# A change to a kernel

A Trainium2 kernel in raw Bass. Each change is traced through the code before it is run; then its result is given, and at the end why.

## The inputs

From the reference program:

~~~python
D_MODEL = 1024
BATCH = 1
SEQ = 128
DEPTH = 1
DEC_BATCH = 1
DEC_SEQ = 512
PAST_LEN = 128
GRID_W = 64
HR = 4
DK_R = 128
DV_R = 128
RET_CHUNK = 64
HG = 4
DK_G = 64
DV_G = 128
GATE_RANK = 16
GLA_TAU = 16.0
GLA_CHUNK = 16
MIX_W = HR * DV_R + HG * DV_G
IN_SIZES = (HR * DK_R, HR * DK_R, HR * DV_R, HR * DV_R,
            HG * DK_G, HG * DK_G, HG * DV_G, HG * DV_G,
            GATE_RANK, GATE_RANK)
IN_COLS = sum(IN_SIZES)
N_GROUPS = 4
EXPERTS_PER_GROUP = 8
N_EXPERTS = N_GROUPS * EXPERTS_PER_GROUP
TOP_K_INNER = 2
D_EXPERT = 256
ROPE_BASE = 10000.0
EPS = 1e-6
kernel_name = 'hybrid_retention_gla_hmoe_diffusion_step'
~~~

The reference program's inputs, by name, type and shape:

~~~text
x_prompt: float32 [1, 128, 1024]
x_sample: float32 [1, 512, 1024]
state_ret_fwd: float32 [1, 1, 4, 128, 128]
state_ret_bwd: float32 [1, 1, 4, 128, 128]
state_gla_fwd: float32 [1, 1, 4, 64, 128]
state_gla_bwd: float32 [1, 1, 4, 64, 128]
c: float32 [1, 1024]
c_ctx: float32 [1024]
w_ada: float32 [1, 1024, 6144]
b_ada: float32 [1, 6144]
norm1_w: float32 [1, 1024]
w_in: float32 [1, 1024, 3616]
ret_decay_fwd: float32 [1, 4]
ret_decay_bwd: float32 [1, 4]
ret_norm_w: float32 [1, 512]
gla_gate_w_fwd: float32 [1, 16, 256]
gla_gate_b_fwd: float32 [1, 256]
gla_gate_w_bwd: float32 [1, 16, 256]
gla_gate_b_bwd: float32 [1, 256]
gla_norm_w: float32 [1, 512]
w_out: float32 [1, 1024, 1024]
norm2_w: float32 [1, 1024]
router_group_w: float32 [1, 1024, 4]
router_group_b: float32 [1, 4]
router_expert_w: float32 [1, 1024, 32]
router_expert_b: float32 [1, 32]
expert_w_gate: float32 [1, 32, 1024, 256]
expert_w_up: float32 [1, 32, 1024, 256]
expert_w_down: float32 [1, 32, 256, 1024]
final_norm_w: float32 [1024]
~~~

## The kernel

This version passes the check below. Parts that the changes do not touch are left out, as marked.

~~~python
from contextlib import ExitStack
import concourse.bass as bass
from concourse import mybir
P = 128
D = 1024
KC = D // P
N_LAT = 512
N_CTX = 128
T = N_LAT + N_CTX
TILES = T // P
CTX = TILES - 1
LT = N_LAT // P
HEADS = 4
GLA_DK = 64
GRID_W = 64
RANK = 16
NE = 32
NG = 4
EPG = NE // NG
DE = 256
FC = DE // P
SLOTS = 64
MAX_OVER = 19
BLOCKS = NE + MAX_OVER
EPS = 1e-6
ITEM = 256
UNIT = KC * ITEM
RING = 4
STRIP = N_LAT + N_LAT - P
LEVELS = [64, 32, 16, 8, 4, 2, 1]
LEV_TILES = [(0, 2), (2, 4), (4, 5)]
IN_COLS = 3616
IN_ITEMS = [("gq", 2048, 256), ("gk", 2304, 256), ("glr", 3584, 32),
# ... lines 34 to 36 left out
IN_BASE = {"gq": 2048, "gk": 2304, "rq": 0, "rk": 512, "gv": 2560, "rv": 1024, "gr": 3072, "rg": 1536, "glr": 3584}
CARRY_AFTER = 12
LEVEL_AFTER = 4
C_IDENT, C_ROT, C_COS, C_SIN, C_MASK = 0, 128, 256, 768, 1280
C_ONES = C_MASK + 7 * P
C_TRI = C_ONES + P
C_IOTA = C_TRI + P
C_TOK = C_IOTA + 64 + 9
C_POS = C_TOK + TILES
C_ONE = C_POS + 2
C_END = C_ONE + 1
R_RELF, R_RELB, R_TF, R_TB = 0, STRIP, 2 * STRIP, 2 * STRIP + N_LAT
R_END = 2 * STRIP + 2 * N_LAT
# ... lines 50 to 52 left out
ALU = mybir.AluOpType
ACT = mybir.ActivationFunctionType
AX = mybir.AxisListType.X
class Steps:
    def __init__(self, sem, order):
        self.sem, self.order, self.n = sem, list(order), 0
    def done(self, ins, key):
        assert self.order[self.n] == key, (self.order[self.n], key)
        self.n += 1
        ins.then_inc(self.sem, 1)
    def wait(self, eng, key):
        eng.wait_ge(self.sem, self.order.index(key) + 1)
def rots_after(i, c):
    seq = [(i, c) for i in range(3, 7) for c in range(2)] + [(7, 0)]
    return seq[seq.index((i, c)) - 1] if (i, c) in seq[1:] else None
def plan_loads():
    loads = [("ada", m, i) for m in range(2) for i in range(4)]
    rest = [("ada", m, i) for m in range(2, 6) for i in range(4)]
    for i in range(len(IN_ITEMS)):
        loads += [("in", i), rest.pop(0)]
    return loads + rest + [("out", n) for n in range(D // ITEM)]
def plan_banks():
    jobs = [("xT", k) for k in range(KC)] + [("xTc", 0), ("xTc", 1)]
    for i, (name, _, w) in enumerate(IN_ITEMS):
        if name in ("gv", "rv"):
            if rots_after(i, 0) is not None:
                jobs.append(("rot", *rots_after(i, 0)))
            jobs += [("v", i, t) for t in range(TILES)]
        else:
            for c in range(max(1, w // P)):
                jobs += [("p", i, c, "lat"), ("p", i, c, "ctx")]
                if rots_after(i, c) is not None:
                    jobs.append(("rot", *rots_after(i, c)))
        if name == "glr":
            jobs += [("z", d, g, part) for d in range(2) for g in range(2) for part in ("lat", "ctx")]
        n = i - LEVEL_AFTER
        if 0 <= n <= len(LEVELS):
            jobs += [("lev", n, m, a) for m in range(len(LEV_TILES)) for a in range(2)]
        if i == CARRY_AFTER + 1:
            jobs += [("kT", d, g) for d in range(2) for g in range(2)]
            jobs += [("gu", d, n) for n in range(4) for d in range(2)]
    jobs += [("modT",)]
    jobs += [job for job, _ in plan_outputs()]
    for t in range(TILES):
        jobs += [("mix", t, n) for n in range(4)]
        if t >= 1:
            jobs += [("hT", t - 1, 0), ("hT", t - 1, 1), ("lg", t - 1)]
    jobs += [("hT", CTX, 0), ("hT", CTX, 1), ("lg", CTX)]
    jobs += [("pos",), ("idx",)]
    return jobs
def plan_outputs():
    order = [("o", "g", "ctx"), ("rs", "ctx"), ("o", "g", 0), ("T", "g", "ctx"), ("rkT",), ("o", "g", 1), ("T", "g", 0),
             ("rst", 0), ("rst", 1), ("o", "g", 2), ("T", "g", 1)] + [("rs", 0, s) for s in range(LT)]
    order += [("o", "g", 3), ("T", "g", 2), ("o", "r", "ctx"), ("T", "g", 3), ("o", "r", 0)]
    for h in range(1, HEADS):
        order += [("rs", h, s) for s in range(LT)] + [("T", "r", "ctx" if h == 1 else h - 2), ("o", "r", h)]
    order += [("T", "r", 2), ("T", "r", 3)]
    return [(job, job[1:] if job[0] in "oT" else None) for job in order]
BLOCKS_OUT = [block for job, block in plan_outputs() if job[0] == "o"]
def build(nc, inp, outs):
# ... lines 113 to 116 left out
    JOBS, LOADS = plan_banks(), plan_loads()
# ... lines 118 to 120 left out
    with ExitStack() as ctx:
        def sb(name, shape, dt=F32):
            return ctx.enter_context(nc.sbuf_tensor(name, shape, dt))
        def sem(name):
            return ctx.enter_context(nc.semaphore(name))
        mod_dram = nc.dram_tensor("mod_rows", (2, 6 * D), F32).ap()
        hn_dram = nc.dram_tensor("hn_rows", (T, D), F32).ap()
        ys_dram = nc.dram_tensor("expert_rows", (BLOCKS * SLOTS, D), F32).ap()
        W = sb("weights", [P, 6 * UNIT])
        X = sb("x_rows", [P, TILES, D])
        H = sb("h_cols", [P, KC * T])
        Q = sb("qkv_gates", [P, 3 * KC * T])
        G = sb("attention", [P, 5 * 4 * T])
        ident = sb("ident", [P, P])
        r_used = [0]
        def rs(*shape):
            n = 1
            for v in shape:
                n *= v
            ap = G[:, 5 * D + r_used[0]:5 * D + r_used[0] + n]
            r_used[0] += n
            return ap if len(shape) == 1 else ap.rearrange("p (a b) -> p a b", a=shape[0]) if len(shape) == 2 else \
                ap.rearrange("p (a b c) -> p a b c", a=shape[0], b=shape[1])
# ... lines 144 to 150 left out
        S = sb("small", [P, 1000])
        at = [0]
        def small(*shape):
            n = 1
            for v in shape:
                n *= v
            ap = S[:, at[0]:at[0] + n]
            at[0] += n
            if len(shape) == 2:
                ap = ap.rearrange("p (a b) -> p a b", a=shape[0])
            if len(shape) == 3:
                ap = ap.rearrange("p (a b c) -> p a b c", a=shape[0], b=shape[1])
            return ap
        ring = [W[:, u * UNIT:(u + 1) * UNIT] for u in range(RING)]
        tail = W[:, RING * UNIT:6 * UNIT]
# ... lines 166 to 169 left out
        wgate = tail[0:2 * RANK, 2688:3200].rearrange("p (d n) -> p d n", d=2)
        ones_s = tail[:, 3200:3328]
        sq = tail[:, 3584:4096].rearrange("p (a b) -> p a b", a=4)
        rstate = tail[:, 0:1024].rearrange("p (d h e) -> p d h e", d=2, h=HEADS)
        kdec = tail[:, 1024:2048].rearrange("p (d h e) -> p d h e", d=2, h=HEADS)
        rsout = tail[:, 2048:3072].rearrange("p (d h e) -> p d h e", d=2, h=HEADS)
        cmask = tail[:, 3072:3584].rearrange("p (h t) -> p h t", h=HEADS)
        hT = H[:, :].rearrange("p (k t) -> p k t", k=KC)
# ... lines 178 to 186 left out
        gqk, cum, lx, lqk = (v.rearrange("p (a g t) -> p a g t", a=2, g=2) for v in (gqk_f, cum_f, lx_f, lqk_f))
# ... lines 188 to 191 left out
        xf = X[:, :, :].rearrange("p t c -> p (t c)")
        strips = xf[:, 0:4 * STRIP].rearrange("p (h x) -> p h x", h=HEADS)
        tft = [xf[:, 4 * STRIP + n * N_LAT:4 * STRIP + (n + 1) * N_LAT] for n in range(2)]
        rel = [Q[:, g0 + 3 * N_LAT + n * STRIP:g0 + 3 * N_LAT + (n + 1) * STRIP] for n in range(2)]
        stmp = [Q[:, g0 + 3 * N_LAT + n * STRIP:g0 + 3 * N_LAT + (n + 1) * STRIP] for n in range(2, 4)]
        qd = [G[:, n * N_LAT:(n + 1) * N_LAT] for n in range(2)]
        qtab = [G[:, (2 + n) * N_LAT:(3 + n) * N_LAT] for n in range(2)]
# ... lines 199 to 225 left out
        cT, cS = small(2, KC), small(2, KC)
        modc, modr = small(64), small(P)
        brow, wrow = small(P), small(P)
        bcol, n1col = small(2, KC), small(KC)
        mcol = small(2 * 2, KC)
        ccol = small(C_END - C_IOTA)
# ... lines 232 to 235 left out
        tot, dec = small(4, TILES), small(4, TILES)
        wcol = small(2, HEADS)
        power = small(TILES)
        st1, st2, st3 = small(4), small(4), small(4)
        rdiff = rs(TILES * (NG + 1))
        oo = rs(TILES, NE)
        oh_slot = rs(2 * TILES, SLOTS)
        oh_block = rs(2 * TILES, BLOCKS)
        bank = [ctx.enter_context(nc.psum_tensor(f"bank{n}", [P, 512], F32)) for n in range(8)]
        mod_ps = bank[7]
        filled = [sem(f"bank{n}_filled") for n in range(NB1)]
        drained = [sem(f"bank{n}_drained") for n in range(NB1)]
        def where(job):
            n = job_at[job]
            return n % NB1, n // NB1
        def bk(job):
            return bank[where(job)[0]]
        def is_filled(eng, job):
            b, turn = where(job)
            eng.wait_ge(filled[b], turn + 1)
        def is_drained(eng, job):
            b, turn = where(job)
            eng.wait_ge(drained[b], turn + 1)
        def drains(ins, job):
            ins.then_inc(drained[where(job)[0]], 1)
        landed = [sem(f"ring{n}_landed") for n in range(RING)]
        ada_used = sem("ada_used")
        s_cond, s_ident, s_tail, s_cols, s_gate, s_row = (
            sem(n) for n in ("cond_landed", "ident_landed", "tables_landed", "columns_landed", "gate_landed", "rows_landed"))
        s_x = [sem(f"x{t}_landed") for t in range(TILES)]
        s_x2 = [sem(f"x{t}_again") for t in range(TILES)]
        s_modw = sem("mod_written")
        s_gs0, s_rc, s_rs0 = sem("gla_states_landed"), sem("strip_inputs_landed"), sem("ret_states_landed")
        s_zero, s_mrow = sem("zeros_written"), sem("mod_rows_landed")
        s_out = sem("outputs_written")
        s_bc, s_rt, s_fin = sem("norm2_rows_landed"), sem("router_landed"), sem("final_rows_landed")
        s_hnw = [sem(f"hn_written{n}") for n in range(2)]
        dve_chain, act_chain, pool_chain = sem("vector_chain"), sem("scalar_chain"), sem("gpsimd_chain")
        NL = len(LEVELS)
        dve_order = ["ms0", "mcol", "hT", "zb", "cum"]
        act_order = ["cS"] + [("ss", t) for t in range(TILES)] + [("xn", t) for t in range(TILES)] + ["lg", "softplus"]
        pool_order = ["rs0"]
        for i in range(len(IN_ITEMS)):
            n = i - LEVEL_AFTER + 1
            if IN_ITEMS[i][0] in ("rq", "rk"):
                pool_order += [("cos", i, c) for c in range(2)]
            if 7 <= i < 7 + HEADS:
                act_order += [("strip", i - 7, d) for d in range(2)]
# ... lines 284 to 291 left out
                pool_order += ["subF", "subB"]
                act_order += ["expF", "expB"]
                dve_order += ["qkF", "qkB"]
        dve_order += ["modc"]
        act_order += ["wcol", ("qtab", 0)]
        pool_order += [("qd", 0)]
        for job, block in plan_outputs():
            n = BLOCKS_OUT.index(block) if block else None
            if job[0] == "o":
                dve_order += [("cen", block)] + ([("on", BLOCKS_OUT[n - 1])] if n else []) + [("ms", block)]
                if block[0] == "r" and block[1] != "ctx" and block[1] < HEADS - 1:
                    act_order += [("qtab", block[1] + 1)]
# ... lines 304 to 320 left out
        pool_s = Steps(sem("gpsimd_steps"), pool_order)
        pool_done = pool_s.done
        def w_src(n):
            load, slot = LOADS[n], ring[n % RING]
            if load[0] == "ada":
                _, m, i = load
                return (w_ada[0].rearrange("(p k) c -> p k c", k=KC)[:, 2 * i:2 * i + 2, m * D:(m + 1) * D],
                        slot.rearrange("p (k c) -> p k c", k=2))
            if load[0] == "in":
                _, c0, w = IN_ITEMS[load[1]]
                return (w_in[0, :, c0:c0 + w].rearrange("(p k) c -> p k c", k=KC),
                        slot[:, 0:KC * w].rearrange("p (k c) -> p k c", k=KC))
            return (w_out[0, :, load[1] * ITEM:(load[1] + 1) * ITEM].rearrange("(k p) c -> p k c", k=KC),
                    slot.rearrange("p (k c) -> p k c", k=KC))
        def load_used(eng, n):
            load = LOADS[n]
            if load[0] == "ada":
                eng.wait_ge(ada_used, len([v for v in LOADS[:n] if v[0] == "ada"]) + 1)
            elif load[0] == "in":
                name, _, w = IN_ITEMS[load[1]]
                is_filled(eng, ("v", load[1], CTX) if name in ("gv", "rv") else ("p", load[1], max(1, w // P) - 1, "ctx"))
            else:
                is_filled(eng, ("mix", CTX, load[1]))
        def load_ready(eng, n):
            eng.wait_ge(landed[n % RING], 16 * (n // RING + 1))
        ex_landed = [sem(f"expert_weights{n}_landed") for n in range(4)]
        xg_landed = [sem(f"tokens{n}_landed") for n in range(4)]
# ... lines 348 to 366 left out
            def load_expert(e, b, s):
                sp.dma_start(exb[b][:, 0:UNIT], ewg_v[bass.ds(e * P, P), :]).then_inc(s, 16)
                sp.dma_start(exb[b][:, UNIT:2 * UNIT], ewu_v[bass.ds(e * P, P), :]).then_inc(s, 16)
                sp.dma_start(exb[b][:, 2 * UNIT:3 * UNIT], ewd_v[bass.ds(e * P, P), :]).then_inc(s, 16)
# ... lines 371 to 400 left out
        def _(pool):
            chain = [0]
            def link(ins):
                chain[0] += 1
                ins.then_inc(pool_chain, 1)
                pool.wait_ge(pool_chain, chain[0])
# ... lines 407 to 417 left out
            for d, v in enumerate((ggwf, ggwb)):
                pool.dma_start(wgate[RANK * d:RANK * (d + 1), d, :], v[0]).then_inc(s_gate, 16)
            link(nc.gpsimd.memset(power, -0.5))
            zero = onorm[0][0:SLOTS].rearrange("p a e -> p (a e)")
            link(nc.gpsimd.memset(zero, 0.0))
            link(nc.gpsimd.memset(wrow, 1.0))
            for cond in range(2):
                r0 = cond * 32
                pool.dma_start(brow[r0:r0 + 32, :], b_ada[0, 2 * D:6 * D].rearrange("(c n) -> c n", n=P)).then_inc(s_mrow, 16)
                pool.dma_start(wrow[r0 + 16:r0 + 24, :], norm2_w[0].rearrange("(c n) -> c n", n=P)).then_inc(s_mrow, 16)
            def root(ap, key, rkey):
                dve.wait(pool, key)
                pool_done(nc.gpsimd.tensor_tensor(ap, ap, power[:, 0:ap.shape[1]], ALU.pow), rkey)
# ... lines 431 to 483 left out
            is_filled(pool, ("gu", 1, 3))
            for d, v in enumerate((srf, srb)):
                pool.dma_start(rstate[:, d], v[0, 0].rearrange("h d e -> d h e")).then_inc(s_rs0, 16)
            is_drained(pool, ("modT",))
            for cond in range(2):
                pool.dma_start(mod_dram[cond:cond + 1, 2 * D:6 * D].rearrange("a (c n) -> (a c) n", n=P),
                               modr[cond * 32:(cond + 1) * 32, :]).then_inc(s_modw, 16)
            def scaled_queries(h):
                act.wait(pool, ("qtab", h))
                if h >= 1:
                    is_filled(pool, ("o", "r", h - 1))
                link(nc.gpsimd.tensor_tensor(qd[0], rqk[:, 0, h, 0:N_LAT], qtab[0], ALU.mult))
                pool_done(nc.gpsimd.tensor_tensor(qd[1], rqk[:, 0, h, 0:N_LAT], qtab[1], ALU.mult), ("qd", h))
            def mod_rows(m, dst):
                for cond in range(2):
                    pool.dma_start(dst[cond], mod_dram[cond:cond + 1, m * D:(m + 1) * D].partition_broadcast(P)).then_inc(s_bc, 16)
            scaled_queries(0)
            for b in BLOCKS_OUT:
                if b[0] == "r" and b[1] != "ctx" and b[1] < HEADS - 1:
                    scaled_queries(b[1] + 1)
                root(st2, ("ms", b), ("rs", b))
                if b == ("r", "ctx"):
                    is_filled(pool, ("o", "g", HEADS - 1))
                    pool.wait_ge(s_modw, 32)
                    mod_rows(2, g1b)
                    mod_rows(3, b2b)
# ... lines 510 to 523 left out
            def gather_block(col, b):
                nc.gpsimd.tensor_copy(idxc[b][:, :], idx[:, col]).then_inc(idxc_set, 1)
            def gather_rows(b, count):
                pool.wait_ge(idxc_set, count)
                pool.sem_inc(gathers_begun, 1)
                pool.indirect_dma_start(xg[b], None, hn_dram[:, :], bass.IndirectOffsetOnAxis(ap=idxc[b][:, :].bitcast(U32), axis=0)
                                        ).then_inc(xg_landed[b], 16)
# ... lines 531 to 566 left out
        def _(sc):
            chain = [0]
            def link(ins):
                chain[0] += 1
                ins.then_inc(act_chain, 1)
                sc.wait_ge(act_chain, chain[0])
# ... lines 573 to 584 left out
            for t in range(TILES):
                sc.wait_ge(s_x[t], 16)
                act.done(f(xn[:, t, :], X[:, t, :], ACT.Square, accum_out=ss[:, t:t + 1]), ("ss", t))
            pool_s.wait(sc, "rs0")
            for t in range(TILES):
                act.done(f(xn[:, t, :].rearrange("p (k j) -> p k j", k=KC), X[:, t, :].rearrange("p (j k) -> p k j", k=KC),
                           ACT.Copy, scale=rstd[:, t:t + 1]), ("xn", t))
            sc.wait_ge(s_cols, 16 * 6)
            link(f(lg, lg, ACT.Exp))
            act.done(f(lg, lg, ACT.Copy, scale=-1.0), "lg")
            for i, (name, _, w) in enumerate(IN_ITEMS):
# ... lines 596 to 673 left out
            def query_tables(h):
                if h == 0:
                    dve.wait(sc, "qkB")
                else:
                    pool_s.wait(sc, ("qd", h - 1))
                link(f(qtab[0], tft[0], ACT.Exp, scale=lg[:, 0, h:h + 1]))
                act.done(f(qtab[1], tft[1], ACT.Exp, scale=lg[:, 1, h:h + 1]), ("qtab", h))
# ... lines 681 to 713 left out
            def turned_tokens(e, n, free):
                sc.wait_ge(xg_turned, e + 1)
                if free is not None:
                    sc.wait_ge(gu_filled, free)
                f(xte[n], bank[n][:, :].rearrange("p (k s) -> p k s", k=KC), ACT.Copy).then_inc(xte_ready, 1)
            def silu(e, n, free):
                sc.wait_ge(gu_filled, e + 1)
                if free is not None:
                    sc.wait_ge(hid_ready, free)
                f(sil[n], bank[2 + n][:, 0:P], ACT.Silu).then_inc(sil_ready, 1)
            def half_rows(e, n, row, written):
                sc.wait_ge(y_filled, e + 1)
                if written is not None:
                    sc.wait_ge(ys_written[n], written)
                f(yb[n][:, 0:512], bank[4 + 2 * n][0:SLOTS, :], ACT.Copy).then_inc(y_half0, 1)
                sc.wait_ge(y_half0, e + 1)
                sc.wait_ge(y_half1, e + 1)
                sc.dma_start(ys_dram[bass.ds(row, SLOTS), :], yb[n]).then_inc(ys_written[n], 16)
            def experts(it, first=False, last=False):
                for b in range(4):
                    e = 4 * it + b
                    if not (last and b == 3):
                        silu(e + 1, (b + 1) % 2, None if first and b == 0 else e)
                        turned_tokens(e + 2, b % 2, e + 1)
                    half_rows(e, b % 2, e * SLOTS, None if first and b < 2 else 32 * it + 16 * (b // 2))
# ... lines 739 to 763 left out
        def _(dv):
            chain = [0]
            def link(ins):
                chain[0] += 1
                ins.then_inc(dve_chain, 1)
                dv.wait_ge(dve_chain, chain[0])
            v = nc.vector
            def mean_square(out, total, n):
                return v.tensor_scalar(out, total, 1.0 / n, EPS, ALU.mult, ALU.add)
            act.wait(dv, ("ss", CTX))
            dve.done(mean_square(rstd, ss, D), "ms0")
            dv.wait_ge(ada_used, 8)
            dv.wait_ge(s_row, 16 * 3)
            dv.wait_ge(s_ident, 32)
            link(v.tensor_tensor(mcol.rearrange("p (m a) k -> p m a k", m=2), mod_ps[:, 0:32].rearrange("p (m a k) -> p m a k", m=2, a=2),
                                 bcol.unsqueeze(2).to_broadcast([P, 2, 2, KC]), ALU.add))
            dve.done(v.scalar_tensor_tensor(mcol[:, 2:4], mcol[:, 2:4], 1.0, n1col.unsqueeze(1).to_broadcast([P, 2, KC]),
                                            ALU.add, ALU.mult), "mcol")
            dve.wait(dv, "mcol")
            for k in range(KC):
                job = ("xT", k)
# ... lines 785 to 807 left out
                            if (m, a) == (0, 0):
                                is_drained(dv, ("lev", n - 1, 2, 1))
                            drains(v.copy_predicated(dst, mask, src), job)
            for i, (name, _, w) in enumerate(IN_ITEMS):
                if name == "glr":
                    dv.wait_ge(s_cols, 16 * 6)
                    for d in range(2):
# ... lines 815 to 832 left out
                    dve.done(v.tensor_tensor(cum[:, 1], cum[:, 1], lqk[:, 1], ALU.subtract), "cum")
# ... lines 834 to 880 left out
                                                        ALU.mult, ALU.add))
                            drains(v.scalar_tensor_tensor(gst[:, d, n, 1], gst[:, d, n - 1, 1], dec[:, 2 * d + 1, t:t + 1],
                                                          src[:, 1], ALU.mult, ALU.add), job)
            dv.wait_ge(ada_used, 24)
            dve.done(v.tensor_copy(modc, mod_ps[:, 64:128]), "modc")
            dv.wait_ge(s_mrow, 16 * 4)
            is_filled(dv, ("modT",))
            link(v.tensor_tensor(modr[0:64, :], bk(("modT",))[0:64, 0:P], brow[0:64, :], ALU.add))
            o = C_ONE - C_IOTA
            drains(v.scalar_tensor_tensor(modr[0:64, :], modr[0:64, :], ccol[0:64, o:o + 1], wrow[0:64, :], ALU.add, ALU.mult), ("modT",))
            def centre(b):
                job, n = ("o", *b), BLOCKS_OUT.index(b)
                is_filled(dv, job)
                if n >= 2:
                    is_filled(dv, ("T", *BLOCKS_OUT[n - 2]))
                src, o = bk(job)[:, :].rearrange("p (a e) -> p a e", a=4), onorm[n % 2][:, :, :]
                if b[0] == "r":
                    link(v.tensor_reduce(st1, src, AX, ALU.add))
                    link(v.tensor_scalar(st1, st1, 1.0 / P, None, ALU.mult))
                    ins = v.tensor_tensor(o, src, st1.unsqueeze(2).to_broadcast([P, 4, P]), ALU.subtract)
                else:
                    ins = v.tensor_copy(o, src)
                dve.done(ins, ("cen", b))
                drains(v.memset(st1[:, 3:4] if b[0] == "g" else st3[:, 3:4], 0.0), job)
            def squares(b):
                act.wait(dv, ("sq", b))
                if BLOCKS_OUT.index(b):
                    dve.wait(dv, ("on", BLOCKS_OUT[BLOCKS_OUT.index(b) - 1]))
                link(v.tensor_reduce(st2, sq, AX, ALU.add))
                dve.done(mean_square(st2, st2, P), ("ms", b))
            def scaled(b):
                pool_s.wait(dv, ("rs", b))
                o = onorm[BLOCKS_OUT.index(b) % 2][:, :, :]
                dve.done(v.tensor_tensor(o, o, st2.unsqueeze(2).to_broadcast([P, 4, P]), ALU.mult), ("on", b))
# ... lines 915 to 927 left out
            dv.wait_ge(s_zero, 32)
            dv.wait_ge(s_out, 32)
            for job, b in plan_outputs():
                if job[0] == "o":
                    n = BLOCKS_OUT.index(b)
                    centre(b)
                    if n:
# ... lines 935 to 994 left out
            def bc(ap, n):
                return ap.unsqueeze(2).to_broadcast([P, ap.shape[1], n])
            def iota(n, rows=TILES):
                return kiota[:, 0:n].unsqueeze(1).to_broadcast([P, rows, n])
            def first_max(x, n):
                m, eq, i = rs(TILES), rs(TILES, n), rs(TILES)
                link(v.tensor_reduce(m, x, AX, ALU.max))
                link(v.tensor_tensor(eq, x, bc(m, n), ALU.is_equal))
                link(v.scalar_tensor_tensor(eq, eq, -100.0, iota(n), ALU.mult, ALU.add))
                link(v.tensor_reduce(i, eq, AX, ALU.min))
                link(v.tensor_scalar(i, i, 100.0, None, ALU.add))
                link(v.tensor_tensor(eq, iota(n), bc(i, n), ALU.is_equal))
                return m, i, eq
# ... lines 1008 to 1087 left out
            def hidden(e, n, free):
                dv.wait_ge(sil_ready, e + 1)
                if free is not None:
                    dv.wait_ge(y_filled, free)
                v.tensor_tensor(hid[n], sil[n].rearrange("p (j s) -> p j s", j=FC),
                                bank[2 + n][:, P:2 * P].rearrange("p (j s) -> p j s", j=FC), ALU.mult).then_inc(hid_ready, 1)
            def half_rows(e, n, written):
                dv.wait_ge(y_filled, e + 1)
                if written is not None:
                    dv.wait_ge(ys_written[n], written)
                v.tensor_copy(yb[n][:, 512:D], bank[5 + 2 * n][0:SLOTS, :]).then_inc(y_half1, 1)
            def experts(it, first=False, last=False):
                for b in range(4):
                    e = 4 * it + b
                    if not (last and b == 3):
                        hidden(e + 1, (b + 1) % 2, None if first and b == 0 else e)
                    half_rows(e, b % 2, None if first and b < 2 else 32 * it + 16 * (b // 2))
# ... lines 1105 to 1117 left out
            def final_rows(t):
                dv.wait_ge(rs3_ready, t + 1)
                v.scalar_tensor_tensor(yo[t], X[:, t, :], rstd[:, t:t + 1], fnb, ALU.mult, ALU.mult).then_inc(yo_ready, 1)
# ... lines 1121 to 1133 left out
        def _(te):
            order = [0]
            def starts(job):
                assert JOBS[order[0]] == job, (JOBS[order[0]], job)
                order[0] += 1
                b, turn = where(job)
                if turn:
                    te.wait_ge(drained[b], turn)
                return bank[b]
            def fills(ins, job):
                ins.then_inc(filled[where(job)[0]], 1)
            mm, tr = nc.tensor.matmul, nc.tensor.transpose
            act.wait(te, "cS")
            mod_cols = mod_ps[:, 0:32].rearrange("p (m a k) -> p m a k", m=2, a=2)
            with te.Fori(0, 2) as m:
                for i in range(4):
                    te.wait_ge(landed[i], 16 * m + 16)
                    w = ring[i].rearrange("p (k c) -> p k c", k=2)
                    for kk in range(2):
                        for k in range(KC):
                            ins = mm(mod_cols[:, bass.ds(m, 1), :, k], w[:, kk, k::KC], cS[:, :, 2 * i + kk].unsqueeze(1),
                                     start=(i == kk == k == 0), stop=(i == 3 and kk == 1), skip_group_check=True)
                    ins.then_inc(ada_used, 1)
            def other_modulations(r):
                n = LOADS.index(("ada", 2 + r // 4, r % 4))
                load_ready(te, n)
                w = ring[n % RING].rearrange("p (k c) -> p k c", k=2)
                o = mod_ps[:, 64:128].rearrange("p (a n) -> p a n", a=2)
                for kk in range(2):
                    for c in range(KC):
                        ch = KC * (r // 4) + c
                        ins = mm(o[:, :, ch], w[:, kk, c * P:(c + 1) * P], cS[:, :, 2 * (r % 4) + kk],
                                 start=(r == kk == c == 0), stop=(r % 4 == 3 and kk == 1), skip_group_check=True)
                ins.then_inc(ada_used, 1)
            te.wait_ge(s_ident, 32)
            act.wait(te, ("xn", CTX))
            for k in range(KC):
                ps = starts(("xT", k))
                for t in range(LT):
                    ins = tr(ps[:, t * P:(t + 1) * P], xn[:, t, k * P:(k + 1) * P], ident[:, :])
                fills(ins, ("xT", k))
            for half in range(2):
                ps = starts(("xTc", half))
                for k in range(4 * half, 4 * half + 4):
                    ins = tr(ps[:, (k % 4) * P:(k % 4 + 1) * P], xn[:, CTX, k * P:(k + 1) * P], ident[:, :])
                fills(ins, ("xTc", half))
            def rotate(i, c):
                job = ("rot", i, c)
                is_drained(te, ("p", i, c, "lat"))
                if (i, c) == (3, 0):
                    te.wait_ge(s_tail, 32)
                ps = starts(job)
                fills(mm(ps[:, :], rot_m, raw[(2 * (i - 3) + c) % 2], start=True, stop=True), job)
            dve.wait(te, "hT")
            for i, (name, _, w) in enumerate(IN_ITEMS):
# ... lines 1189 to 1207 left out
                            fills(ins, ("p", i, c, part))
                        if rots_after(i, c) is not None:
                            rotate(*rots_after(i, c))
                other_modulations(i)
                if name == "glr":
                    te.wait_ge(s_gate, 32)
                    is_drained(te, ("p", i, 0, "ctx"))
# ... lines 1215 to 1256 left out
                                         kTok[:, 4 * d + n, g, GLA_DK * a:GLA_DK * (a + 1)],
                                         vv[:, t, 512 + h * P:512 + (h + 1) * P], start=True, stop=True)
                            fills(ins, job)
            other_modulations(len(IN_ITEMS))
            dve.wait(te, "modc")
            ps = starts(("modT",))
            fills(tr(ps[0:64, 0:P], modc, ident[:, :]), ("modT",))
            for job, b in plan_outputs():
                if job == ("o", "g", 0):
                    te.wait_ge(s_gs0, 32)
                    for d in range(2):
                        is_drained(te, ("gu", d, 3))
# ... lines 1269 to 1275 left out
                if job[0:2] == ("o", "r") and b[1] != "ctx":
                    dve.wait(te, ("rm", b[1]))
                    pool_s.wait(te, ("qd", b[1]))
                ps = starts(job)
                if job[0] == "T":
                    for a in range(4):
                        ins = tr(ps[:, a * P:(a + 1) * P], onorm[BLOCKS_OUT.index(b) % 2][:, a, :], ident[:, :])
                elif job == ("o", "g", "ctx"):
                    for h in range(HEADS):
                        ins = mm(ps[:, h * P:(h + 1) * P], att[:, CTX, h, :], vv[:, CTX, 512 + h * P:512 + (h + 1) * P],
                                 start=True, stop=True)
# ... lines 1287 to 1363 left out
            def turn_tokens(e, n, b, gathered, free):
                te.wait_ge(xg_landed[b], gathered)
                if free is not None:
                    te.wait_ge(xte_ready, free)
                te.sem_inc(turns_begun, 1)
                for k in range(KC):
                    ins = tr(bank[n][:, k * SLOTS:(k + 1) * SLOTS], xg[b][:, k * P:(k + 1) * P], ident[0:SLOTS, 0:SLOTS])
                ins.then_inc(xg_turned, 1)
            def gate_up(e, n, b, free):
                te.wait_ge(xte_ready, e + 1)
                if free is not None:
                    te.wait_ge(hid_ready, free)
                for a, w in enumerate((exg[b], exu[b])):
                    for j in range(FC):
                        o = bank[2 + n][:, (2 * a + j) * SLOTS:(2 * a + j + 1) * SLOTS]
                        for k in range(KC):
                            ins = mm(o, w[:, k, j::FC], xte[n][:, k, :], start=(k == 0), stop=(k == KC - 1))
                ins.then_inc(gu_filled, 1)
            def down(e, n, b, free):
                te.wait_ge(hid_ready, e + 1)
                if free is not None:
                    te.wait_ge(y_half0, free)
                    te.wait_ge(y_half1, free)
                for half in range(2):
                    for j in range(FC):
                        ins = mm(bank[4 + 2 * n + half][0:SLOTS, :], hid[n][:, j, :], exd[b][:, j, half * 512:(half + 1) * 512],
                                 start=(j == 0), stop=(j == FC - 1))
                ins.then_inc(y_filled, 1)
            def experts(it, first=False, last=False):
                for b in range(4):
                    e = 4 * it + b
                    if not (last and b == 3):
                        te.wait_ge(ex_landed[(b + 1) % 4], 48 * it + (48 if b < 3 else 96))
                        gate_up(e + 1, (b + 1) % 2, (b + 1) % 4, None if first and b == 0 else e)
                        turn_tokens(e + 2, b % 2, (b + 2) % 4, 16 * it + (16 if b < 2 else 32), e + 1)
                    down(e, b % 2, b, None if first and b < 2 else e - 1)
# ... lines 1400 to 1426 left out
    half, quarter = P // 2, P // 4
# ... lines 1428 to 1459 left out
_INS = ["x_prompt", "x_sample", "state_ret_fwd", "state_ret_bwd", "state_gla_fwd", "state_gla_bwd", "c", "c_ctx",
# ... lines 1461 to 1464 left out
_OUTS = [(1, N_CTX, D), (1, N_LAT, D), (1, 1, HEADS, P, P), (1, 1, HEADS, P, P), (1, 1, HEADS, GLA_DK, P),
         (1, 1, HEADS, GLA_DK, P)]
def kernel(**inputs):
# ... lines 1468 to 1471 left out
    arrays, ins = {}, []
    given = [(name, np.ascontiguousarray(inputs[name])) for name in _INS]
    for name, a in given + list(zip(("consts", "rconsts"), host_constants())):
        arrays[f"in_{name}"] = a
        ins.append(nc.dram_tensor(f"in_{name}", a.shape, mybir.dt.from_np(a.dtype), kind="ExternalInput").ap())
    outs = [nc.dram_tensor(f"out_{i}", shape, F32, kind="ExternalOutput").ap() for i, shape in enumerate(_OUTS)]
# ... lines 1478 to 1481 left out
~~~

## The check

Each version is built for the chip and then run in the instruction-level simulator with its race detector on. The run must end, and the outputs must be finite and agree with the reference within bounds. A version can fail by a data race, a semaphore race, a deadlock, NaN or inf, wrong values, a read of memory that it has not written, or a refusal by the build. The simulator fills memory that was never written with NaN and refuses most reads of bytes that still belong to an earlier tile. The race detector takes semaphore waits and drains, with what follows from them, as order. Queue order serves between TensorE's matmuls and transposes, except in the row-tile case below; on another engine it does not order a compute instruction's write after an earlier compute instruction's read, whatever the distance. It also counts as data races, when nothing orders them, two engines on one PSUM bank and 32-partition quadrant, reads included; two matmuls from different row tiles of one tiling mode into one bank and quadrant; and two Pool instructions in which different Q7 cores both read or both write the same 16 partitions, the cores being counted from each operand's start partition. A wait on an engine's compute instruction covers its earlier compute instructions. Most reads of SBUF or PSUM bytes last written under another tensor's name are refused, padding included.

## Change 1, to the kernel above

~~~diff
--- before.py
+++ after.py
@@ -65,14 +65,16 @@
 def rots_after(i, c):
     seq = [(i, c) for i in range(3, 7) for c in range(2)] + [(7, 0)]
     return seq[seq.index((i, c)) - 1] if (i, c) in seq[1:] else None
+def rest_after(i):
+    return [0] if i == 0 else [1, 2] if i == 1 else [i + 1]
 def plan_loads():
     loads = [("ada", m, i) for m in range(2) for i in range(4)]
-    rest = [("ada", m, i) for m in range(2, 6) for i in range(4)]
     for i in range(len(IN_ITEMS)):
-        loads += [("in", i), rest.pop(0)]
-    return loads + rest + [("out", n) for n in range(D // ITEM)]
+        loads += [("in", i)] + [("rest", r) for r in rest_after(i)]
+    return loads + [("out", n) for n in range(D // ITEM)]
 def plan_banks():
-    jobs = [("xT", k) for k in range(KC)] + [("xTc", 0), ("xTc", 1)]
+    jobs = [("mr", n) for n in range(4)] + [("xT", 0), ("xT", 1), ("mT",)]
+    jobs += [("xT", k) for k in range(2, KC)] + [("xTc", 0), ("xTc", 1)]
     for i, (name, _, w) in enumerate(IN_ITEMS):
         if name in ("gv", "rv"):
             if rots_after(i, 0) is not None:
@@ -91,7 +93,6 @@
         if i == CARRY_AFTER + 1:
             jobs += [("kT", d, g) for d in range(2) for g in range(2)]
             jobs += [("gu", d, n) for n in range(4) for d in range(2)]
-    jobs += [("modT",)]
     jobs += [job for job, _ in plan_outputs()]
     for t in range(TILES):
         jobs += [("mix", t, n) for n in range(4)]
@@ -101,7 +102,7 @@
     jobs += [("pos",), ("idx",)]
     return jobs
 def plan_outputs():
-    order = [("o", "g", "ctx"), ("rs", "ctx"), ("o", "g", 0), ("T", "g", "ctx"), ("rkT",), ("o", "g", 1), ("T", "g", 0),
+    order = [("o", "g", "ctx"), ("rs", "ctx"), ("o", "g", 0), ("T", "g", "ctx"), ("rkT",), ("o", "g", 1), ("T", "g", 0), ("modT",),
              ("rst", 0), ("rst", 1), ("o", "g", 2), ("T", "g", 1)] + [("rs", 0, s) for s in range(LT)]
     order += [("o", "g", 3), ("T", "g", 2), ("o", "r", "ctx"), ("T", "g", 3), ("o", "r", 0)]
     for h in range(1, HEADS):
@@ -170,6 +171,7 @@
         wgate = tail[0:2 * RANK, 2688:3200].rearrange("p (d n) -> p d n", d=2)
         ones_s = tail[:, 3200:3328]
         sq = tail[:, 3584:4096].rearrange("p (a b) -> p a b", a=4)
+        mod_rows2 = G[0:2, 16 * T:16 * T + 2 * D]
         rstate = tail[:, 0:1024].rearrange("p (d h e) -> p d h e", d=2, h=HEADS)
         kdec = tail[:, 1024:2048].rearrange("p (d h e) -> p d h e", d=2, h=HEADS)
         rsout = tail[:, 2048:3072].rearrange("p (d h e) -> p d h e", d=2, h=HEADS)
@@ -192,6 +194,7 @@
         xf = X[:, :, :].rearrange("p t c -> p (t c)")
         strips = xf[:, 0:4 * STRIP].rearrange("p (h x) -> p h x", h=HEADS)
         tft = [xf[:, 4 * STRIP + n * N_LAT:4 * STRIP + (n + 1) * N_LAT] for n in range(2)]
+        macc = [v.rearrange("p (a c) -> p a c", a=2) for v in (tail[:, 3328:3840], xf[:, 4 * STRIP + 2 * N_LAT:TILES * D])]
         rel = [Q[:, g0 + 3 * N_LAT + n * STRIP:g0 + 3 * N_LAT + (n + 1) * STRIP] for n in range(2)]
         stmp = [Q[:, g0 + 3 * N_LAT + n * STRIP:g0 + 3 * N_LAT + (n + 1) * STRIP] for n in range(2, 4)]
         qd = [G[:, n * N_LAT:(n + 1) * N_LAT] for n in range(2)]
@@ -260,6 +263,7 @@
             ins.then_inc(drained[where(job)[0]], 1)
         landed = [sem(f"ring{n}_landed") for n in range(RING)]
         ada_used = sem("ada_used")
+        mod_summed = sem("mod_summed")
         s_cond, s_ident, s_tail, s_cols, s_gate, s_row = (
             sem(n) for n in ("cond_landed", "ident_landed", "tables_landed", "columns_landed", "gate_landed", "rows_landed"))
         s_x = [sem(f"x{t}_landed") for t in range(TILES)]
@@ -272,11 +276,13 @@
         s_hnw = [sem(f"hn_written{n}") for n in range(2)]
         dve_chain, act_chain, pool_chain = sem("vector_chain"), sem("scalar_chain"), sem("gpsimd_chain")
         NL = len(LEVELS)
-        dve_order = ["ms0", "mcol", "hT", "zb", "cum"]
+        dve_order = ["ms0", "mcol", "hT"]
         act_order = ["cS"] + [("ss", t) for t in range(TILES)] + [("xn", t) for t in range(TILES)] + ["lg", "softplus"]
         pool_order = ["rs0"]
         for i in range(len(IN_ITEMS)):
             n = i - LEVEL_AFTER + 1
+            if IN_ITEMS[i][0] == "glr":
+                dve_order += ["zb", "cum"]
             if IN_ITEMS[i][0] in ("rq", "rk"):
                 pool_order += [("cos", i, c) for c in range(2)]
             if 7 <= i < 7 + HEADS:
@@ -292,11 +298,13 @@
                 pool_order += ["subF", "subB"]
                 act_order += ["expF", "expB"]
                 dve_order += ["qkF", "qkB"]
-        dve_order += ["modc"]
+            dve_order += [("acc", r) for r in rest_after(i)]
         act_order += ["wcol", ("qtab", 0)]
         pool_order += [("qd", 0)]
         for job, block in plan_outputs():
             n = BLOCKS_OUT.index(block) if block else None
+            if job == ("o", "g", 0):
+                dve_order += ["modc"]
             if job[0] == "o":
                 dve_order += [("cen", block)] + ([("on", BLOCKS_OUT[n - 1])] if n else []) + [("ms", block)]
                 if block[0] == "r" and block[1] != "ctx" and block[1] < HEADS - 1:
@@ -326,6 +334,9 @@
                 _, m, i = load
                 return (w_ada[0].rearrange("(p k) c -> p k c", k=KC)[:, 2 * i:2 * i + 2, m * D:(m + 1) * D],
                         slot.rearrange("p (k c) -> p k c", k=2))
+            if load[0] == "rest":
+                c0 = 2 * D + load[1] * ITEM
+                return (w_ada[0, :, c0:c0 + ITEM].rearrange("(p k) c -> p k c", k=KC), slot.rearrange("p (k c) -> p k c", k=KC))
             if load[0] == "in":
                 _, c0, w = IN_ITEMS[load[1]]
                 return (w_in[0, :, c0:c0 + w].rearrange("(p k) c -> p k c", k=KC),
@@ -335,7 +346,9 @@
         def load_used(eng, n):
             load = LOADS[n]
             if load[0] == "ada":
-                eng.wait_ge(ada_used, len([v for v in LOADS[:n] if v[0] == "ada"]) + 1)
+                eng.wait_ge(ada_used, n + 1)
+            elif load[0] == "rest":
+                dve.wait(eng, ("acc", load[1]))
             elif load[0] == "in":
                 name, _, w = IN_ITEMS[load[1]]
                 is_filled(eng, ("v", load[1], CTX) if name in ("gv", "rv") else ("p", load[1], max(1, w // P) - 1, "ctx"))
@@ -484,10 +497,6 @@
             is_filled(pool, ("gu", 1, 3))
             for d, v in enumerate((srf, srb)):
                 pool.dma_start(rstate[:, d], v[0, 0].rearrange("h d e -> d h e")).then_inc(s_rs0, 16)
-            is_drained(pool, ("modT",))
-            for cond in range(2):
-                pool.dma_start(mod_dram[cond:cond + 1, 2 * D:6 * D].rearrange("a (c n) -> (a c) n", n=P),
-                               modr[cond * 32:(cond + 1) * 32, :]).then_inc(s_modw, 16)
             def scaled_queries(h):
                 act.wait(pool, ("qtab", h))
                 if h >= 1:
@@ -502,6 +511,11 @@
                 if b[0] == "r" and b[1] != "ctx" and b[1] < HEADS - 1:
                     scaled_queries(b[1] + 1)
                 root(st2, ("ms", b), ("rs", b))
+                if b == ("g", 1):
+                    is_drained(pool, ("modT",))
+                    for cond in range(2):
+                        pool.dma_start(mod_dram[cond:cond + 1, 2 * D:6 * D].rearrange("a (c n) -> (a c) n", n=P),
+                                       modr[cond * 32:(cond + 1) * 32, :]).then_inc(s_modw, 16)
                 if b == ("r", "ctx"):
                     is_filled(pool, ("o", "g", HEADS - 1))
                     pool.wait_ge(s_modw, 32)
@@ -589,6 +603,9 @@
             for t in range(TILES):
                 act.done(f(xn[:, t, :].rearrange("p (k j) -> p k j", k=KC), X[:, t, :].rearrange("p (j k) -> p k j", k=KC),
                            ACT.Copy, scale=rstd[:, t:t + 1]), ("xn", t))
+            for n in (0, 2):
+                is_filled(sc, ("mr", n))
+                drains(f(mod_rows2[:, n * 512:(n + 1) * 512], bk(("mr", n))[0:2, :], ACT.Copy), ("mr", n))
             sc.wait_ge(s_cols, 16 * 6)
             link(f(lg, lg, ACT.Exp))
             act.done(f(lg, lg, ACT.Copy, scale=-1.0), "lg")
@@ -772,11 +789,16 @@
                 return v.tensor_scalar(out, total, 1.0 / n, EPS, ALU.mult, ALU.add)
             act.wait(dv, ("ss", CTX))
             dve.done(mean_square(rstd, ss, D), "ms0")
-            dv.wait_ge(ada_used, 8)
+            for n in (1, 3):
+                is_filled(dv, ("mr", n))
+                drains(v.tensor_copy(mod_rows2[:, n * 512:(n + 1) * 512], bk(("mr", n))[0:2, :]), ("mr", n))
             dv.wait_ge(s_row, 16 * 3)
             dv.wait_ge(s_ident, 32)
-            link(v.tensor_tensor(mcol.rearrange("p (m a) k -> p m a k", m=2), mod_ps[:, 0:32].rearrange("p (m a k) -> p m a k", m=2, a=2),
-                                 bcol.unsqueeze(2).to_broadcast([P, 2, 2, KC]), ALU.add))
+            is_filled(dv, ("mT",))
+            drains(v.tensor_tensor(mcol.rearrange("p (m a) k -> p m a k", m=2),
+                                   bk(("mT",))[:, 0:32].rearrange("p (m k a) -> p m a k", m=2, a=2),
+                                   bcol.unsqueeze(2).to_broadcast([P, 2, 2, KC]), ALU.add), ("mT",))
+            is_drained(dv, ("mT",))
             dve.done(v.scalar_tensor_tensor(mcol[:, 2:4], mcol[:, 2:4], 1.0, n1col.unsqueeze(1).to_broadcast([P, 2, KC]),
                                             ALU.add, ALU.mult), "mcol")
             dve.wait(dv, "mcol")
@@ -808,6 +830,25 @@
                             if (m, a) == (0, 0):
                                 is_drained(dv, ("lev", n - 1, 2, 1))
                             drains(v.copy_predicated(dst, mask, src), job)
+            def combine(r):
+                n = LOADS.index(("rest", r))
+                load_ready(dv, n)
+                if r >= 2:
+                    dv.wait_ge(mod_summed, r - 1)
+                w = ring[n % RING].rearrange("p (k c) -> p k c", k=KC)
+                for k in range(KC):
+                    for a in range(2):
+                        acc = macc[r % 2][:, a]
+                        if k == 0:
+                            ins = v.tensor_scalar(acc, w[:, k], cS[:, a, k:k + 1], None, ALU.mult)
+                        else:
+                            dv.wait_ge(dve_chain, chain[0] - 1)
+                            ins = v.scalar_tensor_tensor(acc, w[:, k], cS[:, a, k:k + 1], acc, ALU.mult, ALU.add)
+                        if (k, a) == (KC - 1, 1):
+                            dve.done(ins, ("acc", r))
+                        else:
+                            chain[0] += 1
+                            ins.then_inc(dve_chain, 1)
             for i, (name, _, w) in enumerate(IN_ITEMS):
                 if name == "glr":
                     dv.wait_ge(s_cols, 16 * 6)
@@ -881,13 +922,8 @@
                                                         ALU.mult, ALU.add))
                             drains(v.scalar_tensor_tensor(gst[:, d, n, 1], gst[:, d, n - 1, 1], dec[:, 2 * d + 1, t:t + 1],
                                                           src[:, 1], ALU.mult, ALU.add), job)
-            dv.wait_ge(ada_used, 24)
-            dve.done(v.tensor_copy(modc, mod_ps[:, 64:128]), "modc")
-            dv.wait_ge(s_mrow, 16 * 4)
-            is_filled(dv, ("modT",))
-            link(v.tensor_tensor(modr[0:64, :], bk(("modT",))[0:64, 0:P], brow[0:64, :], ALU.add))
-            o = C_ONE - C_IOTA
-            drains(v.scalar_tensor_tensor(modr[0:64, :], modr[0:64, :], ccol[0:64, o:o + 1], wrow[0:64, :], ALU.add, ALU.mult), ("modT",))
+                for r in rest_after(i):
+                    combine(r)
             def centre(b):
                 job, n = ("o", *b), BLOCKS_OUT.index(b)
                 is_filled(dv, job)
@@ -928,6 +964,16 @@
             dv.wait_ge(s_zero, 32)
             dv.wait_ge(s_out, 32)
             for job, b in plan_outputs():
+                if job == ("o", "g", 0):
+                    dv.wait_ge(mod_summed, 16)
+                    dve.done(v.tensor_copy(modc, mod_ps[:, 0:64]), "modc")
+                if job == ("modT",):
+                    dv.wait_ge(s_mrow, 16 * 4)
+                    is_filled(dv, job)
+                    link(v.tensor_tensor(modr[0:64, :], bk(job)[0:64, 0:P], brow[0:64, :], ALU.add))
+                    o = C_ONE - C_IOTA
+                    drains(v.scalar_tensor_tensor(modr[0:64, :], modr[0:64, :], ccol[0:64, o:o + 1], wrow[0:64, :],
+                                                  ALU.add, ALU.mult), job)
                 if job[0] == "o":
                     n = BLOCKS_OUT.index(b)
                     centre(b)
@@ -1144,27 +1190,36 @@
                 ins.then_inc(filled[where(job)[0]], 1)
             mm, tr = nc.tensor.matmul, nc.tensor.transpose
             act.wait(te, "cS")
-            mod_cols = mod_ps[:, 0:32].rearrange("p (m a k) -> p m a k", m=2, a=2)
-            with te.Fori(0, 2) as m:
+            mr = [starts(("mr", n)) for n in range(4)]
+            for m in range(2):
                 for i in range(4):
                     te.wait_ge(landed[i], 16 * m + 16)
                     w = ring[i].rearrange("p (k c) -> p k c", k=2)
-                    for kk in range(2):
-                        for k in range(KC):
-                            ins = mm(mod_cols[:, bass.ds(m, 1), :, k], w[:, kk, k::KC], cS[:, :, 2 * i + kk].unsqueeze(1),
-                                     start=(i == kk == k == 0), stop=(i == 3 and kk == 1), skip_group_check=True)
-                    ins.then_inc(ada_used, 1)
+                    for half in range(2):
+                        for kk in range(2):
+                            ins = mm(mr[2 * m + half][0:2, :], cS[:, :, 2 * i + kk], w[:, kk, half * 512:(half + 1) * 512],
+                                     start=(i == kk == 0), stop=(i == 3 and kk == 1))
+                        if i == 3:
+                            fills(ins, ("mr", 2 * m + half))
+                    te.sem_inc(ada_used, 1)
+            def turn_modulations():
+                for n in range(4):
+                    is_drained(te, ("mr", n))
+                ps = starts(("mT",))
+                for m in range(2):
+                    for k in range(KC):
+                        o = 2 * (m * KC + k)
+                        ins = tr(ps[:, o:o + 2], mod_rows2[:, m * D + k:(m + 1) * D:KC], ident[0:2, 0:2])
+                fills(ins, ("mT",))
             def other_modulations(r):
-                n = LOADS.index(("ada", 2 + r // 4, r % 4))
-                load_ready(te, n)
-                w = ring[n % RING].rearrange("p (k c) -> p k c", k=2)
-                o = mod_ps[:, 64:128].rearrange("p (a n) -> p a n", a=2)
-                for kk in range(2):
-                    for c in range(KC):
-                        ch = KC * (r // 4) + c
-                        ins = mm(o[:, :, ch], w[:, kk, c * P:(c + 1) * P], cS[:, :, 2 * (r % 4) + kk],
-                                 start=(r == kk == c == 0), stop=(r % 4 == 3 and kk == 1), skip_group_check=True)
-                ins.then_inc(ada_used, 1)
+                dve.wait(te, ("acc", r))
+                if r == 0:
+                    te.wait_ge(s_tail, 32)
+                o = mod_ps[:, 0:64].rearrange("p (a n) -> p a n", a=2)
+                for a in range(2):
+                    for c in range(2):
+                        ins = mm(o[:, a, 2 * r + c:2 * r + c + 1], macc[r % 2][:, a, c * P:(c + 1) * P], ones_s[:, 0:1], start=True, stop=True)
+                ins.then_inc(mod_summed, 1)
             te.wait_ge(s_ident, 32)
             act.wait(te, ("xn", CTX))
             for k in range(KC):
@@ -1172,6 +1227,8 @@
                 for t in range(LT):
                     ins = tr(ps[:, t * P:(t + 1) * P], xn[:, t, k * P:(k + 1) * P], ident[:, :])
                 fills(ins, ("xT", k))
+                if k == 1:
+                    turn_modulations()
             for half in range(2):
                 ps = starts(("xTc", half))
                 for k in range(4 * half, 4 * half + 4):
@@ -1208,7 +1265,9 @@
                             fills(ins, ("p", i, c, part))
                         if rots_after(i, c) is not None:
                             rotate(*rots_after(i, c))
-                other_modulations(i)
+                if i >= 1:
+                    for r in rest_after(i - 1):
+                        other_modulations(r)
                 if name == "glr":
                     te.wait_ge(s_gate, 32)
                     is_drained(te, ("p", i, 0, "ctx"))
@@ -1257,11 +1316,11 @@
                                          kTok[:, 4 * d + n, g, GLA_DK * a:GLA_DK * (a + 1)],
                                          vv[:, t, 512 + h * P:512 + (h + 1) * P], start=True, stop=True)
                             fills(ins, job)
-            other_modulations(len(IN_ITEMS))
-            dve.wait(te, "modc")
-            ps = starts(("modT",))
-            fills(tr(ps[0:64, 0:P], modc, ident[:, :]), ("modT",))
             for job, b in plan_outputs():
+                if job == ("o", "g", 0):
+                    other_modulations(rest_after(len(IN_ITEMS) - 1)[-1])
+                if job == ("modT",):
+                    dve.wait(te, "modc")
                 if job == ("o", "g", 0):
                     te.wait_ge(s_gs0, 32)
                     for d in range(2):
@@ -1280,6 +1339,8 @@
                 if job[0] == "T":
                     for a in range(4):
                         ins = tr(ps[:, a * P:(a + 1) * P], onorm[BLOCKS_OUT.index(b) % 2][:, a, :], ident[:, :])
+                elif job == ("modT",):
+                    ins = tr(ps[0:64, 0:P], modc, ident[:, :])
                 elif job == ("o", "g", "ctx"):
                     for h in range(HEADS):
                         ins = mm(ps[:, h * P:(h + 1) * P], att[:, CTX, h, :], vv[:, CTX, 512 + h * P:512 + (h + 1) * P],
~~~

### Trace

1. Hunks in order.
- `plan_loads`: 16 `rest` loads of 256 columns replace ada chunks 2..5, placed by `rest_after`.
- `plan_banks`: adds `mr` 0..3 and `mT`; `modT` moves into `plan_outputs`.
- New views: `mod_rows2` (G, partitions 0:2, columns 10240:12288) and `macc` (tail 3328:3840, xf 4608:5120).
- New semaphore `mod_summed`; `dve_order` gains `acc` and moves `zb`, `cum`, `modc`.
- `w_src` and `load_used`: `rest` case; ada use counted as `n + 1`.
- Pool: `modr` stores move after root of `("g", 1)`.
- ACT and DVE: drain the `mr` banks; DVE builds `mcol` from `mT`.
- DVE: `combine(r)`; `modc` and `modr` move into the output loop.
- TensorE: `Fori` becomes 8 unrolled chunks with swapped operands, then `te.sem_inc(ada_used, 1)`; `turn_modulations`; new `other_modulations`; `modT` branch.

2. Counts. The old code issued modulations 0..14 in the item loop and `other_modulations(len(IN_ITEMS))` for the last of 16, so there are 15 items. `rest_after` gives 0; 1, 2; 3; up to 15 at i=14: 16 in all. Loads are 8 ada, then in0=8, r0=9, in1=10, r1=11, r2=12, in2=13, r3=14, in3=15. A `rest` load is 8*256 = 2048 = UNIT floats, which fits its slot.

3. Bank order. `mr` takes positions 0..3, xT0 and xT1 4 and 5, `mT` 6, xT2 7. TensorE calls `starts` for the four `mr`, then xT0, xT1, and at `k == 1` `turn_modulations()`, then xT2. The assertion agrees. NB1's value is unprinted, but `starts` waits for a drain on any reuse. `"modT" in "oT"` is false, so that job's block is None.

4. Operand shapes. `mr` stationary is `cS[:, :, 2i+kk]` [128,2], moving [128,512], output [2,512], one bank; its start flag is set only at `i == kk == 0`, per bank. The `mT` transposes take [2,128] at step 8 to [128,2] at column 2*(8m+k), matching `p (m k a) -> p m a k`. The columns modulation keeps are the old `k::KC`. All legal.

5. Does `mcol` deadlock? ACT drains `mr` 0 and 2 after its `xn`, DVE drains 1 and 3 before `mcol`, and both depend only on TensorE's first loop. TensorE waits for all four before `mT`, and DVE's `mcol` precedes its xT drains. xT2 needs no more than the banks already drained. No cycle.

6. `combine` hazards. With chain at c: k=0 brings c+1 (a=0) and c+2 (a=1). At k=1, a=0 waits `chain[0] - 1` = c+1, and a=1 waits c+2; each covers the previous write of its own accumulator. The last, k=7 a=1, waits for its k=6 partner and signals `acc`. Read-after-write is closed by `dv.wait_ge(dve_chain, chain[0] - 1)`.

7. Accumulator reuse. r=2 waits `mod_summed` 1, issued at TensorE item 1; r=3 waits 2, issued at item 2 after r=1; r=15 waits 14, so modulations 0..13 are summed. Item i on TensorE waits for `acc` from DVE's item i-1, while DVE's item i needs sums issued no later than TensorE's item i. Load 13 waits for `acc` 0, load 16 for `acc` 2. The pipeline advances.

8. `macc[1]`: 4*896+1024 = 4608, leaving 512 in X. ACT's `xn` reads X there; DVE reaches `combine(1)` only after draining transposes that TensorE began after `act.wait(te, ("xn", CTX))`. `macc[0]` shares 3584:3840 with `sq`; TensorE's sum 14 precedes `("o", "g", "ctx")`, whose fill leads to the first `sq`. `cmask` covers 3072:3584, thus `ones_s` and half of `macc[0]`; its writer is left out, as are the loader of `ones_s` and the other users of G 10240:12288. Nothing can be settled there.

9. Bank 7: each column sum is one complete start/stop matmul. A later start clears written bits, not data, so 64 finished columns survive. `dv.wait_ge(mod_summed, 16)` orders the read into `modc`; layout `(a n)` is kept.

10. Late `modT`: TensorE reaches it after `("T", "g", 0)`, which DVE supplies while handling `("o", "g", 1)`. Pool waits for its drain only after the root of `("g", 1)`, and the root of `("g", 0)` is earlier. The stores still precede `pool.wait_ge(s_modw, 32)`. No cycle.

11. Who guards the ring's first refill? SP's load 4 into `ring[0]` relies on `load_used(0)`: `eng.wait_ge(ada_used, 1)`. The old increment was `ins.then_inc(ada_used, 1)` on the last matmul. The new one is a separate `te.sem_inc(ada_used, 1)`. For m=0, i=0 TensorE queues four matmuls reading 2048 columns of `ring[0]`, then the increment. The Trainium skill's PSUM page states that semaphore operations are sequencer instructions which wait only for dispatch of earlier engine work, and that an increment on a trailing nop is no completion signal; a drain would be needed. None stands between.

12. Is another wait closing it? `landed[0]` >= 16 orders only the earlier load before the matmuls. `mr` fills come at i == 3, and load 4 waits on none of them. Load 8 into `ring[0]` waits `ada_used` 5, again only the bare increment; load 7's predecessor, ring 3 of m=0, does have filled matmuls, but SP does not wait on `filled` there. So SP's DMA write of `ring[0]` can meet the matmul reads. The remaining doubt is the check's line that a wait on an engine's compute instruction covers its earlier compute instructions: if the detector counts the bare increment as such an instruction, this closes. The passing code's other `sem_inc` calls mark beginnings (`turns_begun`, `gathers_begun`), and where DVE needs a second completion count it spends a `memset`.

13. Weighing: shapes, banks, reuse and the moved jobs all close. What stays open is `te.sem_inc(ada_used, 1)` as the sole guard between matmul reads and ring refills, met at loads 4 to 8 on every schedule. Aliasing on unprinted lines ranks behind. The forecast is a data race on the ring slots, with real doubt about how the detector treats that increment.

Verdict before the run: it fails with a data race (chance of passing: 45 in 100).

### Result

The version failed with a data race.

~~~text
RaceCondition: Single-core race (core 0)
WRITE(weights) without proper synchronization with prior op READ(weights) which is PE instruction #1, but this WRITE is only synchronized with PE instructions through #0. The current op is SDMA packets on HWDGE queue of SP (qSPDynamicHW) engines 0,1,2,3,4,5,6,7,8,9,10,11,12,13,14,15 (#4 on engine 0).
Prior Instruction I-2716 :  PE Matmult wait:S[ring0_landed]>=16 out=[dt.float32@bank0_set:[[512, 2], [1, 512]]] in=[dt.float32@weights_set:[[12288, 128], [1, 512]], dt.float32@small_set+16:[[1000, 128], [8, 2]]] start_tensor_calc=True stop_tensor_calc=False tile_size=(128, 32) tile_position=(0, 0) 
Current Instruction I-57 :  SP DMACopy wait:S[ada_used]>=1 out=[dt.float32@weights_set:[[12288, 128], [1024, 2], [1, 1024]]] in=[dt.float32@in_w_ada_set+1024:[[49152, 128], [6144, 2], [1, 1024]]] queue=qSPDynamicHW mode=Copy oob_is_err=True cce_op=AluOpType.bypass single_packet=False ant_dge_precooked=True  update:S[ring0_landed]+=16
~~~

## Trying a fix

Step 11 found this. The write is `SP` load 4, waiting `S[ada_used]>=1`; the read is PE instruction #1, guarded only through #0. Repair: count on the matmuls; chunk 3's last already carries `fills`, so its refill waits on that instead.

~~~diff
--- before.py
+++ after.py
@@ -347,5 +347,8 @@
             load = LOADS[n]
             if load[0] == "ada":
-                eng.wait_ge(ada_used, n + 1)
+                if load[2] == 3:
+                    is_filled(eng, ("mr", 2 * load[1] + 1))
+                else:
+                    eng.wait_ge(ada_used, n + 1 - load[1])
             elif load[0] == "rest":
                 dve.wait(eng, ("acc", load[1]))
@@ -1202,5 +1205,6 @@
                         if i == 3:
                             fills(ins, ("mr", 2 * m + half))
-                    te.sem_inc(ada_used, 1)
+                    if i < 3:
+                        ins.then_inc(ada_used, 1)
             def turn_modulations():
                 for n in range(4):
~~~

Chunks 0 to 2 of each `m` now raise `ada_used` on their last matmul, to 6 in all; `n + 1 - load[1]` gives 1 to 3 and 4 to 6. Chunk 3 is covered by the fills of `mr` 1 and 3. A left-out wait on `ada_used` above 6 would deadlock. The larger risk is a hidden fault: `ones_s` and `macc[0]` share columns with `cmask`, whose writer is left out. Chance of passing: 66 in 100.

The patched version failed with a data race.

~~~text
RaceCondition: Single-core race (core 0)
WRITE(weights) without proper synchronization with prior op READ(weights) which is PE instruction #880, but this WRITE is only synchronized with PE instructions through #876.
Prior Instruction I-3815 :  PE Matmult out=[dt.float32@bank7_set+63:[[512, 128], [1, 1]]] in=[dt.float32@weights_set+11392:[[12288, 128], [1, 1]], dt.float32@x_rows_set+4992:[[5120, 128], [1, 128]]] start_tensor_calc=True stop_tensor_calc=True tile_size=(128, 128) tile_position=(0, 0)  update:S[mod_summed]++1
Current Instruction I-2086 : DVE TensorTensor wait:S[bank0_filled]>=23 out=[dt.float32@weights_set+11264:[[12288, 128], [1, 512]]] in=[dt.float32@bank0_set:[[512, 128], [1, 512]], dt.float32@x_rows_set+384:[[5120, 128], [896, 4], [1, 128]]] op=AluOpType.mult  update:S[bank0_drained]++1
~~~

### A second try, on top of the first

The first fault, on ring refills, is gone; another that it hid now shows. Column 11392 is 8192 + 3200, `ones_s`, read by PE #880, the last matmul of `other_modulations(15)`. The DVE write at 11264 = 8192 + 3072 has the 512 columns of `cmask`, which include it, and multiplies bank 0 by four strips: likely the drain of `("rs", "ctx")`. Its wait reaches only PE #876. The four sums are then #877 to #880, since the change issues them at `("o", "g", 0)`, one job after `("rs", "ctx")`; the old code issued its last modulation before the output loop and did not read `ones_s` there. Sum 15 must come before the fill that releases the `cmask` write, so it moves to `("rs", "ctx")`.

~~~diff
--- before.py
+++ after.py
@@ -1322,5 +1322,5 @@
                             fills(ins, job)
             for job, b in plan_outputs():
-                if job == ("o", "g", 0):
+                if job == ("rs", "ctx"):
                     other_modulations(rest_after(len(IN_ITEMS) - 1)[-1])
                 if job == ("modT",):
~~~

The fill of `("rs", "ctx")` now follows the four sums in TensorE's queue, so the wait on it covers their reads of `ones_s`. TensorE waits for `acc` 15 one job sooner; DVE signals it at the end of its item loop, before any output job, and needs only `mod_summed` 14, so no cycle forms. `mod_summed` still reaches 16 before `modc`. Left are unseen reuses of `macc[1]`, `modr` or G later in the run. Chance of passing: 77 in 100.

The patched version passed the check.

The pass confirms both cures together: refills follow completed matmuls, and sum 15 precedes the `cmask` write; the patched version was not run on a chip. Moving sum 15 gives up TensorE's room to issue `("rs", "ctx")` before `acc` 15. The code of the "likely" drain is left out, but the message agrees with it: the write's wait reaches #876, the instruction just before the four sums, which is the last of `("rs", "ctx")`. "Needs only `mod_summed` 14" is false: `combine(15)` also runs `load_ready(dv, n)`, which adds no cycle.

## Why change 1 failed

The rule for the first fault is in the Trainium skill's PSUM page: sequencer semaphore operations wait only for dispatch, while engine-attached updates fire on completion. The original kernel was protected by `ins.then_inc(ada_used, 1)` on the last matmul of each chunk. By that rule a chip is exposed too, since the DMA may overwrite weights still being read (not run).

The second fault has another rule: where two views share bytes and one engine writes through the new one, every other engine's read through the old one must come before some event for which that writer waits. A wait on a matmul's fill covers TensorE's earlier instructions, not those queued after it. Before the change the modulations multiplied by `cS` and never touched `ones_s`, so their place in TensorE's queue had no bearing on `cmask`. With the sum ahead of the releasing job, that job's fill covers its reads.

The trace in hindsight. The forecast was right about the first race. Step 11 decided it, contrasting the bare `te.sem_inc(ada_used, 1)` with the removed `ins.then_inc(ada_used, 1)`. Step 12's doubt is settled: the checker does not count the bare increment as covering earlier matmuls.

Step 13 is false twice. It has the guard "met at loads 4 to 8": load n waits for load n-4 and the ada loads are 0 to 7, so loads 4 to 11 rest on it. It also says that "reuse and the moved jobs all close", while the late sum 15 was a second race. Step 8 had named the overlap of `cmask` with `ones_s` but left it open, as the writer is on left-out lines. The overlaps of `cmask` with `ones_s` and `macc[0]` remain in the patched version, now ordered by TensorE's queue and the fill. Step 5's "both depend only on TensorE's first loop" is also too narrow: ACT reaches its drains only after Pool's `rs0`, and DVE only after ACT's `("ss", CTX)`; no cycle follows.

To carry over. When a change moves a semaphore increment off an engine instruction, here the last matmul, onto a separate `sem_inc`, check every wait on that count that lets a DMA or another engine overwrite the instruction's operands or use its output: with no drain of that engine and no wait on the instruction's completion before it, the bare increment shows dispatch, not completion. When it adds a late read of a table, check which tile later takes the table's bytes and what releases that write.
